# Feature-major operands for the output projection and the FFN: PE transposes replaced by 32×32 DVE block swaps with a DRAM quadrant exchange

A Trainium2 kernel in Tile, reviewed for correctness before it was run.

## The reference

~~~python
import jax, jax.numpy as jnp
from jax import lax
import numpy as np
D_MODEL = 2048
BATCH = 1
SEQ = 256
DEPTH = 1
DEC_BATCH = 8
DEC_SEQ = 16
PAST_LEN = 128
CHUNK = 64
N_HEADS = 8
HEAD_DIM = 128
ATT_W = N_HEADS * HEAD_DIM
D_CONV = D_MODEL // 2
CONV_W = 31
FFN_CONV_W = 3
D_FF = 5632
Q_BLOCK = 128
EPS = 1e-6
NEG_INF = -1e30
N_IN = 2 * D_CONV + 3 * ATT_W + N_HEADS + 2 * D_MODEL
kernel_name = "hybrid_conformer_fox_streaming_step"
def rmsnorm(x, g):
    xf = x.astype(jnp.float32)
    r = xf * lax.rsqrt(jnp.mean(xf * xf, axis=-1, keepdims=True) + EPS)
    return (r * g.astype(jnp.float32)).astype(x.dtype)
def layernorm(x, g, b):
    xf = x.astype(jnp.float32)
    mu = jnp.mean(xf, axis=-1, keepdims=True)
    xc = xf - mu
    r = xc * lax.rsqrt(jnp.mean(xc * xc, axis=-1, keepdims=True) + EPS)
    return (r * g.astype(jnp.float32) + b.astype(jnp.float32)).astype(x.dtype)
def causal_dwconv(x_ext, w, b):
    c = x_ext.shape[-1]
    y = lax.conv_general_dilated(
        x_ext, w[:, None, :].astype(x_ext.dtype), window_strides=(1,), padding="VALID",
        dimension_numbers=("NWC", "WIO", "NWC"), feature_group_count=c)
    return y + b.astype(y.dtype)
def fox_probs(s, bias, mask):
    return jax.nn.softmax(jnp.where(mask[None, None], s + bias, NEG_INF), axis=-1)
def fox_attention_prompt(q, k, v, logf):
    b, s, h, d = q.shape
    nb = s // Q_BLOCK
    scale = d ** -0.5
    c_t = jnp.transpose(jnp.cumsum(logf, axis=1), (0, 2, 1))
    qb = jnp.transpose(q.reshape(b, nb, Q_BLOCK, h, d), (1, 0, 2, 3, 4))
    cb = jnp.transpose(c_t.reshape(b, h, nb, Q_BLOCK), (2, 0, 1, 3))
    key_pos = jnp.arange(s)
    def block(args):
        i, qi, ci = args
        sc = jnp.einsum("bqhd,bkhd->bhqk", qi, k, preferred_element_type=jnp.float32) * scale
        bias = ci[..., :, None] - c_t[:, :, None, :]
        q_pos = i * Q_BLOCK + jnp.arange(Q_BLOCK)
        p = fox_probs(sc, bias, key_pos[None, :] <= q_pos[:, None])
        return jnp.einsum("bhqk,bkhd->bqhd", p.astype(v.dtype), v)
    o = lax.map(block, (jnp.arange(nb, dtype=jnp.int32), qb, cb))
    return jnp.transpose(o, (1, 0, 2, 3, 4)).reshape(b, s, h * d)
def fox_attention_sample(q, k, v, logf, past_k, past_v, past_logf):
    b, t, h, d = q.shape
    p_len = past_k.shape[1]
    scale = d ** -0.5
    kk = jnp.concatenate([past_k.astype(k.dtype), k], axis=1)
    vv = jnp.concatenate([past_v.astype(v.dtype), v], axis=1)
    lf = jnp.concatenate([past_logf.astype(jnp.float32), logf], axis=1)
    c_t = jnp.transpose(jnp.cumsum(lf, axis=1), (0, 2, 1))
    sc = jnp.einsum("bqhd,bkhd->bhqk", q, kk, preferred_element_type=jnp.float32) * scale
    bias = c_t[:, :, p_len:, None] - c_t[:, :, None, :]
    mask = jnp.arange(p_len + t)[None, :] <= (p_len + jnp.arange(t))[:, None]
    p = fox_probs(sc, bias, mask)
    o = jnp.einsum("bhqk,bkhd->bqhd", p.astype(vv.dtype), vv)
    return o.reshape(b, t, h * d)
def hybrid_layer(x, conv_buf, ffn_buf, attn_fn,
                 norm_mix_g, w_in, b_forget, conv_dw_w, conv_dw_b, conv_ln_g, conv_ln_b,
                 conv_pw_out, q_norm_g, k_norm_g, w_att_out, w_out,
                 norm_ffn_g, w_up, ffn_dw_w, ffn_dw_b, w_down):
    b, t, _ = x.shape
    h = rmsnorm(x, norm_mix_g)
    proj = h @ w_in
    o0 = 2 * D_CONV
    o1 = o0 + ATT_W
    o2 = o1 + ATT_W
    o3 = o2 + ATT_W
    o4 = o3 + N_HEADS
    o5 = o4 + D_MODEL
    glu_in = proj[..., :o0]
    q = proj[..., o0:o1].reshape(b, t, N_HEADS, HEAD_DIM)
    k = proj[..., o1:o2].reshape(b, t, N_HEADS, HEAD_DIM)
    v = proj[..., o2:o3].reshape(b, t, N_HEADS, HEAD_DIM)
    f_logit = proj[..., o3:o4]
    gate_a = jax.nn.sigmoid(proj[..., o4:o5])
    gate_b = jax.nn.sigmoid(proj[..., o5:])
    u = glu_in[..., :D_CONV] * jax.nn.sigmoid(glu_in[..., D_CONV:])
    ext = jnp.concatenate([conv_buf.astype(u.dtype), u], axis=1)
    z = layernorm(causal_dwconv(ext, conv_dw_w, conv_dw_b), conv_ln_g, conv_ln_b)
    a_out = (z * jax.nn.sigmoid(z)) @ conv_pw_out
    new_conv = ext[:, -(CONV_W - 1):]
    q = rmsnorm(q, q_norm_g)
    k = rmsnorm(k, k_norm_g)
    logf = jax.nn.log_sigmoid(f_logit.astype(jnp.float32) + b_forget.astype(jnp.float32))
    b_out = attn_fn(q, k, v, logf) @ w_att_out
    x = x + (gate_a * a_out + gate_b * b_out) @ w_out
    h2 = rmsnorm(x, norm_ffn_g)
    up = h2 @ w_up
    g_half = up[..., :D_FF]
    u_half = up[..., D_FF:]
    ext_f = jnp.concatenate([ffn_buf.astype(g_half.dtype), g_half], axis=1)
    gc = causal_dwconv(ext_f, ffn_dw_w, ffn_dw_b)
    x = x + (jax.nn.silu(gc) * u_half) @ w_down
    new_ffn = ext_f[:, -(FFN_CONV_W - 1):]
    return x, new_conv, new_ffn, k, v, logf
def setup_inputs(seed: int = 0) -> dict:
    key = jax.random.key(seed)
    ks = jax.random.split(key, 32)
    f32 = jnp.float32
    nrm = lambda k, shape, s: (jax.random.normal(k, shape, f32) * s)
    b_forget = (jnp.linspace(1.0, 6.0, N_HEADS, dtype=f32)[None, :]
                + nrm(ks[7], (DEPTH, N_HEADS), 0.1))
    return {
        "x_prompt": nrm(ks[0], (BATCH, SEQ, D_MODEL), 1.0),
        "x_sample": nrm(ks[1], (DEC_BATCH, DEC_SEQ, D_MODEL), 1.0),
        "cache_k": nrm(ks[2], (DEPTH, DEC_BATCH, PAST_LEN, N_HEADS, HEAD_DIM), 1.0),
        "cache_v": nrm(ks[3], (DEPTH, DEC_BATCH, PAST_LEN, N_HEADS, HEAD_DIM), 1.0),
        "cache_logf": jax.nn.log_sigmoid(b_forget[:, None, None, :]
                                          + nrm(ks[4], (DEPTH, DEC_BATCH, PAST_LEN, N_HEADS), 1.0)),
        "state_conv": nrm(ks[5], (DEPTH, DEC_BATCH, CONV_W - 1, D_CONV), 0.5),
        "state_ffn": nrm(ks[6], (DEPTH, DEC_BATCH, FFN_CONV_W - 1, D_FF), 1.0),
        "norm_mix_g": 1.0 + nrm(ks[8], (DEPTH, D_MODEL), 0.05),
        "w_in": nrm(ks[9], (DEPTH, D_MODEL, N_IN), D_MODEL ** -0.5),
        "b_forget": b_forget,
        "conv_dw_w": nrm(ks[10], (DEPTH, CONV_W, D_CONV), CONV_W ** -0.5),
        "conv_dw_b": nrm(ks[11], (DEPTH, D_CONV), 0.02),
        "conv_ln_g": 1.0 + nrm(ks[12], (DEPTH, D_CONV), 0.05),
        "conv_ln_b": nrm(ks[13], (DEPTH, D_CONV), 0.02),
        "conv_pw_out": nrm(ks[14], (DEPTH, D_CONV, D_MODEL), D_CONV ** -0.5),
        "q_norm_g": 1.0 + nrm(ks[15], (DEPTH, HEAD_DIM), 0.05),
        "k_norm_g": 1.0 + nrm(ks[16], (DEPTH, HEAD_DIM), 0.05),
        "w_att_out": nrm(ks[17], (DEPTH, ATT_W, D_MODEL), ATT_W ** -0.5),
        "w_out": nrm(ks[18], (DEPTH, D_MODEL, D_MODEL), D_MODEL ** -0.5),
        "norm_ffn_g": 1.0 + nrm(ks[19], (DEPTH, D_MODEL), 0.05),
        "w_up": nrm(ks[20], (DEPTH, D_MODEL, 2 * D_FF), D_MODEL ** -0.5),
        "ffn_dw_w": nrm(ks[21], (DEPTH, FFN_CONV_W, D_FF), FFN_CONV_W ** -0.5),
        "ffn_dw_b": nrm(ks[22], (DEPTH, D_FF), 0.02),
        "w_down": nrm(ks[23], (DEPTH, D_FF, D_MODEL), D_FF ** -0.5),
    }
def reference(x_prompt, x_sample, cache_k, cache_v, cache_logf, state_conv, state_ffn,
              norm_mix_g, w_in, b_forget, conv_dw_w, conv_dw_b, conv_ln_g, conv_ln_b,
              conv_pw_out, q_norm_g, k_norm_g, w_att_out, w_out,
              norm_ffn_g, w_up, ffn_dw_w, ffn_dw_b, w_down):
    bp = x_prompt.shape[0]
    xp = x_prompt
    xs = x_sample
    pk, pv, plf, pconv, pffn = [], [], [], [], []
    sk, sv, slf, sconv, sffn = [], [], [], [], []
    for l in range(DEPTH):
        weights = (norm_mix_g[l], w_in[l], b_forget[l], conv_dw_w[l], conv_dw_b[l],
                   conv_ln_g[l], conv_ln_b[l], conv_pw_out[l], q_norm_g[l], k_norm_g[l],
                   w_att_out[l], w_out[l], norm_ffn_g[l], w_up[l], ffn_dw_w[l], ffn_dw_b[l],
                   w_down[l])
        zero_conv = jnp.zeros((bp, CONV_W - 1, D_CONV), xp.dtype)
        zero_ffn = jnp.zeros((bp, FFN_CONV_W - 1, D_FF), xp.dtype)
        xp, c_p, f_p, k_p, v_p, lf_p = hybrid_layer(
            xp, zero_conv, zero_ffn, fox_attention_prompt, *weights)
        ck, cv, clf = cache_k[l], cache_v[l], cache_logf[l]
        attn_s = lambda q, k, v, lf, ck=ck, cv=cv, clf=clf: fox_attention_sample(q, k, v, lf, ck, cv, clf)
        xs, c_s, f_s, k_s, v_s, lf_s = hybrid_layer(
            xs, state_conv[l], state_ffn[l], attn_s, *weights)
        pk.append(k_p); pv.append(v_p); plf.append(lf_p); pconv.append(c_p); pffn.append(f_p)
        sk.append(k_s); sv.append(v_s); slf.append(lf_s); sconv.append(c_s); sffn.append(f_s)
    return (xp, xs,
            jnp.stack(pk), jnp.stack(pv), jnp.stack(plf), jnp.stack(pconv), jnp.stack(pffn),
            jnp.stack(sk), jnp.stack(sv), jnp.stack(slf), jnp.stack(sconv), jnp.stack(sffn))
_drawn_inputs = setup_inputs
def setup_inputs(seed=0):
    import zlib
    import numpy as np
    out = dict(_drawn_inputs(seed))
    spreads = {}
    factors = {'conv_dw_b': 3.81,
     'conv_ln_g': 2.827,
     'conv_ln_b': 7.848,
     'q_norm_g': 7.641,
     'ffn_dw_b': 5.864}
    for name, (base, spread) in spreads.items():
        noise = np.random.default_rng([zlib.crc32(name.encode()), seed]).standard_normal(out[name].shape)
        drawn = base * np.exp(spread * noise) if base else spread * noise
        out[name] = __import__('jax').numpy.asarray(drawn.astype(out[name].dtype))
    for name, factor in factors.items():
        out[name] = (out[name] * factor).astype(out[name].dtype)
    return out
~~~

## The kernel before

This version passed the check below.

Parts that the change does not touch are left out, as marked.

~~~python
from contextlib import ExitStack
import concourse.bass as bass
import concourse.tile as tile
from concourse import mybir
from concourse.masks import make_identity
from concourse._compat import with_exitstack
F32 = mybir.dt.float32
F32R = mybir.dt.float32r
AF = mybir.ActivationFunctionType
ALU = mybir.AluOpType
PSUM = bass.MemoryType.PSUM
ENG = mybir.EngineType
P = 128
DM = 2048
NT = 384
NTT = 3
H = 8
DC = 1024
CW = 31
DFF = 5632
EPS = 1e-6
NEG = -1e30
O_A, O_B, O_Q, O_K, O_V, O_GA, O_GB = 0, 1024, 2048, 3072, 4096, 5128, 7176
ATT_FIRST = 5
CONV_START = 56
CONV_RATE = ((CONV_START, 0.0), (176, 1.3), (240, 0.6), (1 << 20, 1.4))
LN_LAG = 4
SPLIT_AHEAD, EVAC_AHEAD = 150, 60
R_FFN, R_DWB, R_LNG, R_LNB, R_FDB, R_QG, R_N = 0, 16, 24, 32, 40, 84, 85
WARM, WARM_MID, WARM_END = 6, 2, 4
@with_exitstack
def hybrid_step(
    ctx: ExitStack,
    tc: tile.TileContext,
    x_prompt, x_sample, cache_k, cache_v, cache_logf, state_conv, state_ffn,
    norm_mix_g, w_in, b_forget, conv_dw_w, conv_dw_b, conv_ln_g, conv_ln_b,
    conv_pw_out, q_norm_g, k_norm_g, w_att_out, w_out,
    norm_ffn_g, w_up, ffn_dw_w, ffn_dw_b, w_down,
    y_prompt, y_sample, prompt_k, prompt_v, prompt_logf, prompt_conv, prompt_ffn,
    sample_k, sample_v, sample_logf, sample_conv, sample_ffn,
):
    nc = tc.nc
    def pool(name, side="left", bufs=1, space=None):
        kw = dict(name=name, bufs=bufs, reuse_waits="tile")
        if space is not None:
            kw["space"] = space
        else:
            kw["side"] = side
        cm = tc.tile_pool(**kw)
        p = cm.__enter__()
        return p, lambda: cm.__exit__(None, None, None)
    cp, close_cp = pool("consts")
    wp, close_wp = pool("weights")
    gp, close_gp = pool("acts")
    acc, close_acc = pool("acc", bufs=5, space=PSUM)
    misc, close_misc = pool("misc", bufs=3, space=PSUM)
    def acc_tile():
        return acc.tile([P, 512], F32, tag="acc", name="acc")
    def misc_tile():
        return misc.tile([P, 512], F32, tag="misc", name="misc")
    def f(ap):
        return ap.bitcast(F32)
    mm = nc.tensor.matmul
    tr = nc.tensor.transpose
    tt = nc.vector.tensor_tensor
    stt = nc.vector.scalar_tensor_tensor
    ts = nc.vector.tensor_scalar
    p_x0, close_x0 = pool("x0", side="left")
    xs = [p_x0.tile([P, NTT, 512], F32, name=f"xs{n}") for n in range(4)]
    xin = [x_prompt[0, 0:P, :], x_prompt[0, P:2 * P, :], x_sample.rearrange("b t d -> (b t) d")]
    newest = {}
    def queued(d, chain=True):
        e = d.ins.engine
        if chain and e in newest:
            tc.add_manual_dep(d.ins, newest[e], mybir.DependencyInfo(
                mybir.DependencyClass.NoSync, mybir.DependencyReason.DATA), reason="queue")
        newest[e] = d.ins.name
    def load_x(c, n, sample_queue=None):
        cs = slice(c * P, (c + n) * P)
        o = c % 4 * P
        queued(nc.sync.dma_start(xs[c // 4][:, 0:2, o:o + n * P],
                                 x_prompt[0, :, cs].rearrange("(t p) d -> p t d", p=P)))
        queued((sample_queue or nc.sync).dma_start(xs[c // 4][:, 2, o:o + n * P], xin[2][:, cs]))
    ident = cp.tile([P, P], F32, name="ident")
    make_identity(nc, ident[:])
    def newton_rsqrt(r, s, m):
        nc.scalar.activation(s, m, AF.Sqrt)
        nc.vector.reciprocal(r, s)
        tt(s, r, r, op=ALU.mult)
        tt(s, s, m, op=ALU.mult)
        ts(s, s, -0.5, 1.5, op0=ALU.mult, op1=ALU.add)
        tt(r, r, s, op=ALU.mult)
    def rsqrt(m, shape, p, tag):
        s = p.tile(shape, F32, tag=tag + "s", name=tag + "s")
        r = p.tile(shape, F32, tag=tag + "r", name=tag + "r")
        newton_rsqrt(r[:], s[:], m)
        return r
    def fetch(srcs, by_row=False):
        raw = wp.tile([P, 2, 512], F32, tag="raw", bufs=3, name="raw")
# ... lines 100 to 107 left out
    def split(raw, o, by_row=False):
        hi = wp.tile([P, 2, 512], F32R, tag="hi", bufs=2, name="hi")
        lo = wp.tile([P, 2, 512], F32R, tag="lo", bufs=2, name="lo")
# ... lines 111 to 121 left out
    V_COLS = [[(O_V + 344 * i, 344)] for i in range(3)]
    K_COLS = [[(O_K + 512 * i, 512)] for i in range(2)]
    Q_COLS = [[(O_Q + 512 * i, 512)] for i in range(2)]
    GLU_COLS = [[(O_B + 256 * g, 256), (O_A + 256 * g, 256)] for g in range(4)]
    GA_COLS = [[(O_GA + 512 * g, 512)] for g in range(4)]
    GB_COLS = [[(O_GB + 512 * g, 512)] for g in range(4)]
    N_COLS = [[(512 * g, 512)] for g in range(4)]
    FFN_PLAN = [("up", g) for g in range(5)] + [("down", (0, 1, 2, 3))]
# ... lines 130 to 150 left out
    x_left = list(range(4, 16, 2))
    def after(units, fn):
        later.append([units, fn])
    def ahead(n):
        while plan and len(ready) < n:
            with tc.high_priority(offset=SPLIT_AHEAD):
                if x_left and (len(plan) - v_last) in range(3, 14, 2):
                    load_x(x_left.pop(0), 2)
                ready.append(split(*fetch(plan.pop(0))))
    def grouped(tiles):
        def get(k):
            t = tiles[k // 4]
            return t[:, 0, k % 4, :], t[:, 1, k % 4, :]
        return get
    def tick(sides):
# ... lines 166 to 170 left out
        for g in sides:
            next(g, None)
    def gemm(jobs, sides=()):
        for js in jobs:
            js = js if isinstance(js, tuple) else (js,)
            for j in js:
                nb = 4 if j["kind"] == "A" else NTT
                j["ps"] = [(misc_tile if j is not js[0] and i == 2 else acc_tile)() for i in range(nb)]
            for j, k in [(j, k + i) for k in range(0, js[0]["nk"], 2) for j in js for i in range(2)]:
                nb, n, nk, ps = len(j["ps"]), j["n"], j["nk"], j["ps"]
                kk = k % 2
                if kk == 0:
                    ahead(2)
                    hi, lo = ready.pop(0)
                ah, al = j["act"](k)
                st, sp = k == 0, k == nk - 1
                for m in range(nb):
                    s = slice(m * P, (m + 1) * P)
                    if j["kind"] == "A":
                        o = ps[m][:, :NT]
                        mm(o, hi[:, kk, s], ah, start=st, stop=False)
                        mm(o, hi[:, kk, s], al, start=False, stop=False)
                        mm(o, lo[:, kk, s], ah, start=False, stop=sp)
                    else:
                        o = ps[m][:, :n]
                        mm(o, ah[:, s], hi[:, kk, :n], start=st, stop=False)
                        mm(o, ah[:, s], lo[:, kk, :n], start=False, stop=False)
                        mm(o, al[:, s], hi[:, kk, :n], start=False, stop=sp)
                if sp:
                    with tc.high_priority(offset=EVAC_AHEAD):
                        for m in range(nb):
                            j["evac"](m, ps[m])
                    if "done" in j:
                        j["done"]()
                tick(sides)
    def drain(g):
        for _ in g:
            pass
    def job(kind, nk, act, evac, n=512, done=None):
        d = dict(kind=kind, nk=nk, act=act, evac=evac, n=n)
        if done is not None:
            d["done"] = done
        return d
    hT = [gp.tile([P, 2, 4, NT], F32R, tag=f"G{g}", name=f"hT{g}") for g in range(4)]
    gm = cp.tile([P, 16], F32, name="gm")
    gm_row = p_x0.tile([16, P], F32, name="gm_row")
    ssx = p_x0.tile([P, NTT, 4], F32, name="ssx")
    junk = p_x0.tile([P, 512], F32, name="junk")
    def x_chunk(c):
        ps = misc_tile()
        for t in range(NTT):
            tr(ps[:, t * P:(t + 1) * P], xs[c // 4][:, t, c % 4 * P:(c % 4 + 1) * P], ident[:])
        g = gm[:, c:c + 1]
        hi, lo = hT[c // 4][:, 0, c % 4, :], hT[c // 4][:, 1, c % 4, :]
        nc.scalar.activation(hi, ps[:, :NT], AF.Identity, scale=g)
        stt(lo, ps[:, :NT], g, f(hi), op0=ALU.mult, op1=ALU.subtract)
    pe_order = tc.manual_schedule(engines={ENG.PE})
    pe_order.__enter__()
    with tc.manual_schedule(engines={ENG.SP, ENG.Activation, ENG.DVE}):
        nc.vector.memset(junk[:, 0:1], 0.0)
        nc.scalar.activation(junk[:, 1:2], junk[:, 0:1], AF.Identity)
        load_x(0, 1, nc.scalar)
        load_x(1, 1, nc.scalar)
        raws = [fetch(plan.pop(0), by_row=True)]
        raws.append(fetch(plan.pop(0)))
        load_x(2, 2)
        nc.scalar.dma_start(gm_row[:], norm_mix_g[0].rearrange("(c p) -> c p", p=P))
        warm = misc_tile()
        for i in range(WARM):
            mm(warm[:, :P], ident[:], ident[:], start=True, stop=True)
        pv = misc_tile()
        tr(pv[:, :16], gm_row[:], ident[:16, :16])
        nc.vector.tensor_copy(gm[:], pv[:, :16])
        x_chunk(0)
        for i in range(WARM_MID):
            mm(warm[:, :P], ident[:], ident[:], start=True, stop=True)
        x_chunk(1)
        for i in range(WARM_END):
            mm(warm[:, :P], ident[:], ident[:], start=True, stop=True)
        ready.append(split(*raws[0], by_row=True))
        ready.append(split(*raws[1]))
    rs1 = cp.tile([P, NTT], F32, name="rs1")
    rs1b = cp.tile([P, NT], F32, name="rs1b")
    def diagonals(p, r, tag):
        dg = p.tile([P, NTT, P], F32, tag=tag + "d", name=tag + "d")
        for t in range(NTT):
            ts(dg[:, t, :], ident[:], r[:, t:t + 1], None, op0=ALU.mult)
        return dg
    def over_partitions(dg, dst):
        ps = misc_tile()
        for t in range(NTT):
            mm(ps[:, t * P:(t + 1) * P], ones[:], dg[:, t, :], start=True, stop=True)
        nc.scalar.copy(dst, ps[:, :NT])
    p_sg, close_sg = pool("panels", side="right")
    def panels(name):
        return [p_sg.tile([P, NTT, 512], F32, tag=f"S{n}", name=f"{name}{n}") for n in range(4)]
    p_cv, close_cv = pool("conv", side="right")
    p_qkv, close_qkv = pool("qkv", side="right")
    vt = p_qkv.tile([P, NTT, 1032], F32, name="vt")
    kt = p_qkv.tile([P, NTT, 1024], F32, name="kt")
    qt = p_qkv.tile([P, NTT, 1024], F32, name="qt")
    vrow = p_x0.tile([P, P], F32, name="vrow")
# ... lines 273 to 276 left out
    kg = p_qkv.tile([P, P], F32, name="kg")
    nc.gpsimd.dma_start(kg[:], k_norm_g[0].partition_broadcast(P))
    bf = p_qkv.tile([P, H], F32, name="bf")
    nc.gpsimd.dma_start(bf[:], b_forget[0].partition_broadcast(P))
    ones = cp.tile([P, P], F32, name="ones")
    nc.gpsimd.memset(ones[:], 1.0)
    avg = cp.tile([P, P], F32, name="avg")
    nc.gpsimd.memset(avg[:], 1.0 / DC)
    gt = p_qkv.tile([P, P], F32, name="gt")
    nc.gpsimd.affine_select(out=gt[:], in_=ones[:], pattern=[[-1, P]], compare_op=ALU.is_ge, fill=0.0,
                            base=-1, channel_multiplier=1)
    uo = p_qkv.tile([P, 2 * P], F32, name="uo")
# ... lines 289 to 291 left out
    bm = p_qkv.tile([P, P], F32, name="bm")
# ... lines 293 to 296 left out
    mk = p_qkv.tile([P, 2, P], F32, name="mk")
# ... lines 298 to 305 left out
    col = cp.tile([P, R_N], F32, name="col")
    qgs = cp.tile([P, 1], F32, name="qgs")
# ... lines 308 to 312 left out
    def first_norm():
# ... lines 314 to 325 left out
        mt = p_x0.tile([P, NTT], F32, name="mt")
# ... lines 327 to 339 left out
    lg = p_qkv.tile([P, NTT, H], F32, name="lg")
    ssq = p_qkv.tile([P, 2, NTT, H], F32, name="ssq")
    def tok_evac(dst, c0, n, sq=None):
        def ev(t, ps):
# ... lines 344 to 347 left out
            if sq is not None:
                for i in range(n // P):
                    jk = p_qkv.tile([P, P], F32, tag="jk", bufs=2, name="jk")
# ... lines 351 to 356 left out
    ut = gp.tile([P, 8, NT], F32, tag="G4", name="ut")
    sgb = [None, None]
    def glu_evac(g):
        def ev(m, ps):
            if m < 2:
                sgb[m] = p_cv.tile([P, NT], F32, tag="sgb", bufs=2, name="sgb")
# ... lines 363 to 369 left out
    sm = p_cv.tile([P, NT], F32, name="sm")
    def conv():
        states, exts = {}, {}
        def load_state(c):
            states[c] = p_cv.tile([120, 2, P], F32, tag="sc", bufs=1, name="sc")
            nc.sync.dma_start(states[c][:], state_conv[0, :, :, c * P:(c + 1) * P]
                                  .rearrange("(i b) r p -> i (b r) p", i=2).rearrange("i r p -> r i p"))
        def fill(c):
            ext = exts[c] = p_cv.tile([P, 24, 46], F32, tag="ext", bufs=2, name="ext")
# ... lines 379 to 388 left out
            su = p_cv.tile([P, 2, P], F32, tag="su", bufs=1, name="su")
# ... lines 390 to 409 left out
        todo = [(c, w) for c in range(8) for w in range(CW)]
        done = due = 0
        for t in range(1 << 20):
            due += next(r for end, r in CONV_RATE if t < end)
            if t == CONV_START - 12:
                load_state(0)
            if t == CONV_START - 4:
                fill(0)
            while done < min(due, len(todo)):
                c, w = todo[done]
                tap(c, w)
                if w == 8 and c < 7:
                    load_state(c + 1)
                if w == 22 and c < 7:
                    fill(c + 1)
                done += 1
            if done == len(todo):
                return
            yield
    conv_steps = conv()
    cw = cp.tile([P, CW * 8], F32, name="cw")
    fw = cp.tile([P, 3 * 44], F32, name="fw")
    def weight_columns():
        for _ in range(24):
            yield
        cwr = p_x0.tile([124, 2, P], F32, name="cwr")
        nc.sync.dma_start(
            cwr[:], conv_dw_w[0].rearrange("w (c p) -> (w c) p", p=P).rearrange("(i r) p -> r i p", i=2))
        fwr = p_x0.tile([66, 2, P], F32, name="fwr")
        nc.sync.dma_start(
            fwr[:], ffn_dw_w[0].rearrange("w (c p) -> (w c) p", p=P).rearrange("(i r) p -> r i p", i=2))
        for _ in range(16):
            yield
        for i in range(2):
            ps = misc_tile()
            tr(ps[:, :124], cwr[:, i, :], ident[:124, :124])
            tr(ps[:, 128:128 + 66], fwr[:, i, :], ident[:66, :66])
            nc.vector.tensor_copy(cw[:, i * 124:(i + 1) * 124], ps[:, :124])
            nc.vector.tensor_copy(fw[:, i * 66:(i + 1) * 66], ps[:, 128:128 + 66])
            yield
    gemm([(v_jobs[0], v_jobs[1])] + [job("A", 16, ha, glu_evac(g)) for g in range(4)],
         [first_norm(), weight_columns(), conv_steps])
    close_x0()
    gemm([v_jobs[2]], [conv_steps])
    def tiny(name):
        return p_qkv.tile([P, NTT, H], F32, name=name)
    z, e, r, s2, pl = tiny("lz"), tiny("le"), tiny("lr"), tiny("ls"), tiny("lpoly")
    tt(z[:], vt[:, :, 1024:1032], bf[:].unsqueeze(1).to_broadcast([P, NTT, H]), op=ALU.add)
    stt(e[:].rearrange("p a b -> p (a b)"), z[:].rearrange("p a b -> p (a b)"), -1.0,
        z[:].rearrange("p a b -> p (a b)"), op0=ALU.mult, op1=ALU.max)
    nc.scalar.activation(e[:], e[:], AF.Exp, scale=-1.0)
    ts(r[:], e[:], 2.0, None, op0=ALU.add)
    nc.vector.reciprocal(r[:], r[:])
    tt(e[:], e[:], r[:], op=ALU.mult)
    tt(s2[:], e[:], e[:], op=ALU.mult)
    ts(pl[:], s2[:], 1.0 / 17.0, None, op0=ALU.mult)
    fl = lambda t: t[:].rearrange("p a b -> p (a b)")
    for n in (15, 13, 11, 9, 7, 5, 3):
        stt(fl(pl), fl(pl), 1.0 / n, fl(s2), op0=ALU.add, op1=ALU.mult)
    stt(fl(pl), fl(pl), 1.0, fl(e), op0=ALU.add, op1=ALU.mult)
    ts(z[:], z[:], 0.0, None, op0=ALU.min)
    stt(fl(lg), fl(pl), -2.0, fl(z), op0=ALU.mult, op1=ALU.add)
    nc.sync.dma_start(prompt_logf[0, 0].rearrange("(t p) h -> p t h", p=P), lg[:, 0:2, :])
    nc.sync.dma_start(sample_logf[0].rearrange("b t h -> (b t) h"), lg[:, 2, :])
    nc.sync.dma_start(prompt_v[0, 0].rearrange("(t p) h d -> p t (h d)", p=P), vt[:, 0:2, 0:1024])
    nc.sync.dma_start(sample_v[0].rearrange("b t h d -> (b t) (h d)"), vt[:, 2, 0:1024])
    p_dr, close_dr = pool("dram", space=bass.MemoryType.DRAM)
    p_b, close_b = pool("bias", side="right")
    lp = p_b.tile([P, 8, H], F32, name="lp")
    nc.sync.dma_start(lp[:], cache_logf[0].rearrange("b p h -> p b h"))
    c_dr = p_dr.tile([H, 3 * P], F32, name="c_dr")
    d_dr = p_dr.tile([64, P], F32, name="d_dr")
    def bias_rows():
        for _ in range(6):
            yield
        crow = p_b.tile([H, 3 * P], F32, name="crow")
        ps = misc_tile()
        mm(ps[:H, :2 * P], lg[:, 0, :], uo[:], start=True, stop=False)
        mm(ps[:H, P:2 * P], lg[:, 1, :], uo[:, :P], start=False, stop=True)
        nc.scalar.activation(crow[:, :2 * P], ps[:H, :2 * P], AF.Copy, scale=-1.0)
        ps = misc_tile()
        mm(ps[:H, :P], lg[:, 2, :], bm[:], start=True, stop=True)
        nc.scalar.activation(crow[:, 2 * P:], ps[:H, :P], AF.Copy, scale=-1.0)
        drow = p_b.tile([64, P], F32, name="drow")
        ps = misc_tile()
        mm(ps[:64, :P], lp[:].rearrange("p b h -> p (b h)"), gt[:], start=True, stop=True)
        nc.scalar.copy(drow[:], ps[:64, :P])
        nc.sync.dma_start(c_dr[:], crow[:])
        nc.sync.dma_start(d_dr[:], drow[:])
    def head_rsqrt(a):
        ssf = ssq[:, a].rearrange("p t h -> p (t h)")
        ts(ssf, ssf, 1.0 / P, EPS, op0=ALU.mult, op1=ALU.add)
        return rsqrt(ssf, [P, NTT * H], p_qkv, f"rq{a}")[:].rearrange("p (t h) -> p t h", t=NTT)
    gemm([job("B", 16, ha, tok_evac(kt, 512 * i, 512, 0)) for i in range(2)], [bias_rows(), conv_steps])
    close_b()
    rk = head_rsqrt(0)
    for t in range(NTT):
        k3 = kt[:, t, :].rearrange("p (h d) -> p h d", h=H)
        tt(k3, k3, rk[:, t, :].unsqueeze(2).to_broadcast([P, H, P]), op=ALU.mult)
        tt(k3, k3, kg[:].unsqueeze(1).to_broadcast([P, H, P]), op=ALU.mult)
    nc.sync.dma_start(prompt_k[0, 0].rearrange("(t p) h d -> p t (h d)", p=P), kt[:, 0:2, :])
    nc.sync.dma_start(sample_k[0].rearrange("b t h d -> (b t) (h d)"), kt[:, 2, :])
    gemm([job("B", 16, ha, tok_evac(qt, 512 * i, 512, 1)) for i in range(2)], [conv_steps])
    rq = head_rsqrt(1)
    for t in range(NTT):
        q3 = qt[:, t, :].rearrange("p (h d) -> p h d", h=H)
        tt(q3, q3, rq[:, t, :].unsqueeze(2).to_broadcast([P, H, P]), op=ALU.mult)
    p_att, close_att = pool("att", side="right")
    qz = [p_att.tile([P, 4, 2, 48], F32, name=f"qz{i}") for i in range(2)]
    pz = [p_att.tile([P, 4, 2, 48], F32, name=f"pz{i}") for i in range(2)]
    for t_ in qz + pz:
        nc.gpsimd.memset(t_[:], 0.0)
    def by_stream(ap):
        return ap.rearrange("p (g r t) -> p g r t", g=4, r=2)
    def padded(t_, b):
        r = b % 2
        return t_[:, b // 2].rearrange("p r x -> p (r x)")[:, 32 * r:32 * r + 32]
    kcs, vbs = {}, {}
    def load_k(h):
        kcs[h] = []
        for b2 in range(2):
            kc = p_att.tile([P, 4, P], F32, tag="kc", bufs=2, name="kc")
            nc.sync.dma_start(kc[:], cache_k[0, 4 * b2:4 * b2 + 4, :, h, :].rearrange("b p d -> p b d"))
            kcs[h].append(kc)
    def load_v(h):
        vc = p_att.tile([P, 8, P], F32, tag="vc", bufs=2, name="vc")
        nc.sync.dma_start(vc[:], cache_v[0, :, :, h, :].rearrange("b p d -> p b d"))
        bs = p_att.tile([P, 5 * P], F32, tag="bs", bufs=2, name="bs")
        nc.sync.dma_start(bs[:, 0:P], c_dr[h, 0:P].partition_broadcast(P))
        nc.sync.dma_start(bs[:, P:3 * P], c_dr[h, 0:2 * P].partition_broadcast(P))
        nc.sync.dma_start(bs[:, 4 * P:5 * P], c_dr[h, 2 * P:3 * P].partition_broadcast(P))
        nc.sync.dma_start(bs[:, 3 * P:4 * P], d_dr[:].rearrange("(b h) k -> b h k", h=H)[:, h:h + 1, :]
                          .to_broadcast([8, 16, P]))
# ... lines 543 to 547 left out
    def head_past_keys(d):
        kTs = p_att.tile([P, 8, P], F32, tag="kTs", bufs=1, name="kTs")
# ... lines 550 to 557 left out
    def head_operands(d):
        hs = d["hs"]
        d["vc"], d["bs"] = vbs[d["h"]]
        qT = p_att.tile([P, NT], F32, tag="qT", bufs=2, name="qT")
        kT = p_att.tile([P, NT], F32, tag="kT", bufs=2, name="kT")
# ... lines 563 to 572 left out
    def head_scores(d):
# ... lines 574 to 584 left out
        pr = p_att.tile([P, 5 * P], F32, tag="pr", bufs=2, name="pr")
        mx = p_att.tile([P, 9], F32, tag="mx", bufs=2, name="mx")
# ... lines 587 to 596 left out
    def head_probs(d):
        pr = d["pr"]
        pT = p_att.tile([P, 4, P], F32, tag="pT", bufs=2, name="pT")
# ... lines 600 to 607 left out
    def head_out(d):
# ... lines 609 to 615 left out
        on = p_att.tile([P, P], F32, tag="on", bufs=2, name="on")
# ... lines 617 to 627 left out
    def attention():
# ... lines 629 to 633 left out
        for t in range(max(at) + 1):
# ... lines 635 to 639 left out
            yield
    def sig_evac(dst, g):
        def ev(t, ps):
            nc.scalar.activation(dst[g][:, t, :], ps[:], AF.Sigmoid, scale=rs1[:, t:t + 1])
        return ev
# ... lines 645 to 653 left out
    aHL = [p_hl.tile([P, 2, 4, NT], F32R, name=f"aHL{i}") for i in range(2)]
    for h in range(H):
        v = qt[:, :, h * P:(h + 1) * P]
        hi, lo = (aHL[h // 4][:, i, h % 4, :].rearrange("p (t q) -> p t q", t=NTT) for i in range(2))
        nc.scalar.copy(hi, v)
        tt(lo, v, f(hi), op=ALU.subtract)
    close_qkv()
    p_zt, close_zt = pool("zt")
    zt = [p_zt.tile([P, 2, 4, NT], F32R, name=f"zt{i}") for i in range(2)]
    p_z, close_z = pool("z", side="right")
    sgB = [p_z.tile([P, NTT, 512], F32, name=f"sgB{n}") for n in range(4)]
    tc.keep_in_program_order(nc.gpsimd.dma_start(sample_conv[0, :, 0:14, :], state_conv[0, :, 16:30, :]))
    def layer_norm():
        la, lb = (p_cv.tile([P, 2, NT], F32, tag="ext", bufs=2, name=f"ln{i}") for i in range(2))
        mu, r = la[:, 0, :], la[:, 1, :]
        vr = p_cv.tile([P, NTT], F32, name="vr")
        ps = misc_tile()
        mm(ps[:, :NT], avg[:], sm[:], start=True, stop=True)
        nc.scalar.copy(mu, ps[:, :NT])
        yield
        yield
        for c in range(8):
            v, sq = ut[:, c, :], lb[:, c % 2, :]
            tt(v, v, mu, op=ALU.subtract)
            if c == 0:
                nc.scalar.activation(sm[:], v, AF.Square)
            else:
                nc.scalar.activation(sq, v, AF.Square)
                tt(sm[:], sm[:], sq, op=ALU.add)
            yield
        yield
        yield
        ps = misc_tile()
        for t in range(NTT):
            mm(ps[:, t:t + 1], sm[:, t * P:(t + 1) * P], avg[:, 0:1], start=True, stop=True)
# ... lines 689 to 696 left out
        for c in range(8):
            v = ut[:, c, :]
            tt(v, v, r, op=ALU.mult)
            nc.scalar.activation(v, v, AF.Silu, scale=col[:, R_LNG + c:R_LNG + c + 1],
                                 bias=col[:, R_LNB + c:R_LNB + c + 1])
            hi, lo = zt[c // 4][:, 0, c % 4, :], zt[c // 4][:, 1, c % 4, :]
            nc.scalar.copy(hi, v)
            tt(lo, v, f(hi), op=ALU.subtract)
            yield
            yield
# ... lines 707 to 711 left out
    def ao_evac(g):
        def ev(t, ps):
            b = sgB[g][:, t, :]
            tt(b, ps[:], b, op=ALU.mult)
        return ev
    ln_steps = conv_branch()
    gemm([j for g in range(4) for j in (job("B", 16, ha, sig_evac(sgB, g)), job("B", 8, grouped(aHL), ao_evac(g)))],
         [ln_steps])
    drain(ln_steps)
    mix = [gp.tile([P, 2, 4, NT], F32R, tag=f"G{g}", name=f"mix{g}") for g in range(4)]
    def pw_evac(g):
        def ev(t, ps):
            a, b = sgA[g][:, t, :], sgB[g][:, t, :]
            tt(a, ps[:], a, op=ALU.mult)
            tt(a, a, b, op=ALU.add)
        return ev
    def mix_chunk(c):
        ps = misc_tile()
        for t in range(NTT):
            tr(ps[:, t * P:(t + 1) * P], sgA[c // 4][:, t, c % 4 * P:(c % 4 + 1) * P], ident[:])
        hi, lo = mix[c // 4][:, 0, c % 4, :], mix[c // 4][:, 1, c % 4, :]
        nc.scalar.copy(hi, ps[:, :NT])
        tt(lo, ps[:, :NT], f(hi), op=ALU.subtract)
    def pw_done(g):
        def done():
            for m in range(4):
                after(3 + m, lambda c=4 * g + m: mix_chunk(c))
        return done
    gemm([job("B", 8, grouped(zt), pw_evac(g), done=pw_done(g)) for g in range(4)])
    close_z()
    close_zt()
    close_hl()
    close_cv()
    p_x2, close_x2 = pool("x2")
    xg = [p_x2.tile([P, 2, 4, NT], F32R, name=f"xg{g}") for g in range(4)]
    p_w, close_w = pool("norm2", side="right")
    ss2 = p_w.tile([P, NTT, 4], F32, name="ss2")
    r2 = p_w.tile([P, NTT], F32, name="r2")
    y = []
    def load_y():
        y.extend(panels("y"))
        for n in range(4):
            for t in range(NTT):
                nc.sync.dma_start(y[n][:, t, :], xin[t][:, n * 512:(n + 1) * 512])
    def wo_evac(n):
        def ev(t, ps):
            ys = y[n][:, t, :]
            tt(ys, ps[:], ys, op=ALU.add)
            jk = p_w.tile([P, 512], F32, tag="jk", bufs=1, name="jk2")
            nc.scalar.activation(jk[:], ys, AF.Square, accum_out=ss2[:, t, n:n + 1])
        return ev
    def x_chunk2(c):
        ps = misc_tile()
        for t in range(NTT):
            tr(ps[:, t * P:(t + 1) * P], y[c // 4][:, t, c % 4 * P:(c % 4 + 1) * P], ident[:])
        g = col[:, R_FFN + c:R_FFN + c + 1]
        hi, lo = xg[c // 4][:, 0, c % 4, :], xg[c // 4][:, 1, c % 4, :]
        nc.scalar.activation(hi, ps[:, :NT], AF.Identity, scale=g)
        stt(lo, ps[:, :NT], g, f(hi), op0=ALU.mult, op1=ALU.subtract)
    def wo_done(n):
        def done():
            for m in range(4):
                after(2 + 2 * m, lambda c=4 * n + m: x_chunk2(c))
            if n == 3:
                second_norm()
        return done
    def second_norm():
        m2 = p_w.tile([P, NTT], F32, name="m2")
        nc.vector.tensor_reduce(m2[:], ss2[:], axis=mybir.AxisListType.X, op=ALU.add)
        ts(m2[:], m2[:], 1.0 / DM, EPS, op0=ALU.mult, op1=ALU.add)
        newton_rsqrt(r2[:], p_w.tile([P, NTT], F32, name="r2s")[:], m2[:])
    after(8, load_y)
    gemm([job("B", 16, grouped(mix), wo_evac(n), done=wo_done(n)) for n in range(4)])
    p_f, close_f = pool("ffn")
    def block():
        return p_f.tile([P, NTT * 512], F32, tag="block", bufs=4, name="block")
    def swap_blocks(dst, src, q):
        nc.vector.transpose(dst.rearrange("p i q c -> p q i c"), src.rearrange("p (q i c) -> p q i c", q=q, i=4))
    def quadrants_out(src, n):
        d = p_dr.tile([4, 32, 4, n], F32, tag="turn", bufs=4, name="turn")
        for i in range(4):
            nc.sync.dma_start(d[:, :, i, :].rearrange("j r n -> r j n"),
                              src[32 * i:32 * i + 32, :].rearrange("r (j n) -> r j n", j=4))
        return d
    def quadrants_in(dst, d):
        nc.sync.dma_start(dst, d[:].rearrange("j r i n -> (j r) (i n)"))
    sft = p_f.tile([P, 44, 32], F32, name="sft")
    sf_rows = state_ffn[0].rearrange("b r f -> (b r) f")
    sr, sw = block()[:, :1408], block()[:, :1408]
    nc.gpsimd.memset(sr, 0.0)
    for i in range(4):
        nc.sync.dma_start(sr[32 * i:32 * i + 16, :], sf_rows[:, 1408 * i:1408 * (i + 1)])
    swap_blocks(sw.rearrange("p (i q c) -> p i q c", i=4, c=32), sr, 11)
    quadrants_in(sft[:].rearrange("p a c -> p (a c)"), quadrants_out(sw, 352))
    extf = [p_f.tile([P, 24, 18], F32, name=f"extf{m}") for m in range(4)]
    for m in range(4):
        nc.gpsimd.memset(extf[m][:, 0, 0:2], 0.0)
    xa = grouped(xg)
    acts, gates = {}, {}
    def natural(ap):
        return ap.rearrange("p (t i c) -> p i t c", t=NTT, i=4)
    class Turned:
        def __init__(self):
            self.rows, self.work = block(), block()
            w = self.work[:].rearrange("p (i t q c) -> p i t q c", i=4, t=NTT, c=32)
            self.w = [w[:, :, t] for t in range(NTT)]
        def evac(self, t, ps):
            rows = self.rows[:, 512 * t:512 * (t + 1)]
            nc.scalar.activation(rows, ps[:], AF.Identity, scale=r2[:, t:t + 1])
            swap_blocks(self.w[t], rows, 4)
        def moved(self):
            out = block()
            quadrants_in(out[:], quadrants_out(self.work[:], 384))
            return out[:].rearrange("p (a q c) -> p a q c", a=12, q=4)
    def up_g_done(g, box):
        def done():
            cs = slice(512 * g, 512 * (g + 1))
            rows = box[0].rows
            nc.sync.dma_start(prompt_ffn[0, 0, :, cs], rows[126:128, 512:1024])
            for r in range(2):
                nc.sync.dma_start(sample_ffn[0, :, r, cs], rows[14 + r::16, 1024:])
            gd = box[0].moved()
            def fill():
                for m in range(4):
                    c = 4 * g + m
                    e = extf[m]
                    nc.scalar.copy(e[:, :, 2:18].rearrange("p (a h) x -> p a h x", h=2),
                                   gd[:, :, m, :].rearrange("p a (h x) -> p a h x", h=2))
                    e5 = e[:].rearrange("p (i t h) x -> p i t h x", t=NTT, h=2)
                    nc.gpsimd.tensor_copy(e5[:, :, 2, :, 0:2],
                                          sft[:, c, 0:16].rearrange("p (i h r) -> p i h r", i=4, h=2))
                    nc.gpsimd.tensor_copy(e5[:, :, 0:2, 1, 0:2], e5[:, :, 0:2, 0, 16:18])
                    nc.gpsimd.tensor_copy(e5[:, 1:4, 0:2, 0, 0:2], e5[:, 0:3, 0:2, 1, 16:18])
                    nc.gpsimd.tensor_copy(e5[:, 0, 1, 0, 0:2], e5[:, 3, 0, 1, 16:18])
            after(3, fill)
            def taps():
                gcs = gates[g] = [p_f.tile([P, NT], F32, tag="gc", bufs=6, name="gc") for _ in range(4)]
                for w in range(3):
                    for m in range(4):
# ... lines 851 to 854 left out
                        if w == 0:
                            ts(o, v, wc, col[:, R_FDB + c:R_FDB + c + 1], op0=ALU.mult, op1=ALU.add)
                        else:
                            stt(o, v, wc, o, op0=ALU.mult, op1=ALU.add)
                for m in range(4):
                    nc.scalar.activation(gcs[m][:], gcs[m][:], AF.Silu)
            after(5, taps)
        return done
    def up_u_done(g, box):
        def done():
            ud = box[0].moved()
            acts[g] = gp.tile([P, 2, 4, NT], F32R, tag=f"G{g % 5}", name=f"act{g}")
            def product():
                for m in range(4):
                    a = p_f.tile([P, NT], F32, tag="ac", bufs=2, name="ac")
                    tt(a[:].rearrange("p (a c) -> p a c", c=32), ud[:, :, m, :],
                       gates[g][m][:].rearrange("p (a c) -> p a c", c=32), op=ALU.mult)
                    av = a[:].rearrange("p (i t c) -> p i t c", i=4, t=NTT)
                    hi, lo = natural(acts[g][:, 0, m, :]), natural(acts[g][:, 1, m, :])
                    nc.scalar.copy(hi, av)
                    tt(lo, av, f(hi), op=ALU.subtract)
            after(3, product)
        return done
    def up_jobs(g):
        def half(finish):
            box = []
            def ev(t, ps):
                if t == 0:
                    box.append(Turned())
                box[0].evac(t, ps)
            return job("B", 16, xa, ev, done=finish(g, box))
        return [half(up_g_done), half(up_u_done)]
    def down_jobs(gs, last):
        def evac(n):
            def ev(t, ps):
                ys = y[n][:, t, :]
                tt(ys, ps[:], ys, op=ALU.add)
                if last:
                    dst = [y_prompt[0, 0:P], y_prompt[0, P:2 * P], y_sample.rearrange("b t d -> (b t) d")][t]
                    nc.sync.dma_start(dst[:, n * 512:(n + 1) * 512], ys)
            return ev
        def act(k):
            return grouped([acts[g] for g in gs])(k)
        return [job("B", 4 * len(gs), act, evac(n)) for n in range(4)]
    for what, g in FFN_PLAN:
        gemm(up_jobs(g) if what == "up" else down_jobs(g, g[-1] == 10))
    pe_order.__exit__(None, None, None)
    close_f()
# ... lines 903 to 909 left out
    close_cp()
    close_dr()
_INS = ["x_prompt", "x_sample", "cache_k", "cache_v", "cache_logf", "state_conv", "state_ffn",
        "norm_mix_g", "w_in", "b_forget", "conv_dw_w", "conv_dw_b", "conv_ln_g", "conv_ln_b",
        "conv_pw_out", "q_norm_g", "k_norm_g", "w_att_out", "w_out",
        "norm_ffn_g", "w_up", "ffn_dw_w", "ffn_dw_b", "w_down"]
_OUTS = [((1, 256, 2048), "float32"), ((8, 16, 2048), "float32"),
# ... lines 917 to 920 left out
def kernel(**inputs):
# ... lines 922 to 928 left out
    for name in _INS:
        a = _np.ascontiguousarray(inputs[name])
        arrays[f"in_{name}_dram"] = a
        args.append(nc.dram_tensor(f"in_{name}_dram", a.shape, _mybir.dt.from_np(a.dtype), kind="ExternalInput").ap())
    for i, (shape, dtype) in enumerate(_OUTS):
        dt = _mybir.dt.from_np(_np.dtype(dtype))
        args.append(nc.dram_tensor(f"out_{i}_dram", shape, dt, kind="ExternalOutput").ap())
    with _tile.TileContext(nc) as tc:
        hybrid_step(tc, *args)
    r = _run(nc, [arrays], core_ids=[0])
    return tuple(r.results[0][f"out_{i}_dram"] for i in range(len(_OUTS)))
~~~

## The change

The gated mix and the second-norm input were turned to feature-major by TensorE transposes through PSUM. This version reuses the FFN's `Turned` path for both. VectorE swaps 32×32 blocks, DMAs exchange the quadrants through a DRAM tile, and ScalarE and VectorE split the result into hi and lo parts. TensorE is left to the matmuls, and the moves get scheduling priority through `MOVE_AHEAD`.

~~~diff
--- before.py
+++ after.py
@@ -24,9 +24,9 @@
 ATT_FIRST = 5
 CONV_START = 56
 CONV_RATE = ((CONV_START, 0.0), (176, 1.3), (240, 0.6), (1 << 20, 1.4))
 LN_LAG = 4
-SPLIT_AHEAD, EVAC_AHEAD = 150, 60
+SPLIT_AHEAD, EVAC_AHEAD, MOVE_AHEAD = 150, 60, 400
 R_FFN, R_DWB, R_LNG, R_LNB, R_FDB, R_QG, R_N = 0, 16, 24, 32, 40, 84, 85
 WARM, WARM_MID, WARM_END = 6, 2, 4
 @with_exitstack
 def hybrid_step(
@@ -202,8 +202,34 @@
                             j["evac"](m, ps[m])
                     if "done" in j:
                         j["done"]()
                 tick(sides)
+    p_dr, close_dr = pool("dram", space=bass.MemoryType.DRAM)
+    def swap_blocks(dst, src, q):
+        nc.vector.transpose(dst.rearrange("p i q c -> p q i c"), src.rearrange("p (q i c) -> p q i c", q=q, i=4))
+    def quadrants_out(src, n):
+        d = p_dr.tile([4, 32, 4, n], F32, tag="turn", bufs=4, name="turn")
+        with tc.high_priority(offset=MOVE_AHEAD):
+            for i in range(4):
+                nc.sync.dma_start(d[:, :, i, :].rearrange("j r n -> r j n"),
+                                  src[32 * i:32 * i + 32, :].rearrange("r (j n) -> r j n", j=4))
+        return d
+    def quadrants_in(dst, d):
+        with tc.high_priority(offset=MOVE_AHEAD):
+            nc.sync.dma_start(dst, d[:].rearrange("j r i n -> (j r) (i n)"))
+    class Turned:
+        def __init__(self, block, rows):
+            self.block, self.rows, self.work = block, rows, block()
+            w = self.work[:].rearrange("p (i t q c) -> p i t q c", i=4, t=NTT, c=32)
+            self.w = [w[:, :, t] for t in range(NTT)]
+        def swap(self, t):
+            swap_blocks(self.w[t], self.rows[:, t, :], 4)
+        def moved(self):
+            out = self.block()
+            quadrants_in(out[:], quadrants_out(self.work[:], 384))
+            return out[:].rearrange("p (i t q c) -> p i t q c", i=4, t=NTT, q=4)
+    def natural(ap):
+        return ap.rearrange("p (t i c) -> p i t c", t=NTT, i=4)
     def drain(g):
         for _ in g:
             pass
     def job(kind, nk, act, evac, n=512, done=None):
@@ -472,9 +498,8 @@
     nc.sync.dma_start(prompt_logf[0, 0].rearrange("(t p) h -> p t h", p=P), lg[:, 0:2, :])
     nc.sync.dma_start(sample_logf[0].rearrange("b t h -> (b t) h"), lg[:, 2, :])
     nc.sync.dma_start(prompt_v[0, 0].rearrange("(t p) h d -> p t (h d)", p=P), vt[:, 0:2, 0:1024])
     nc.sync.dma_start(sample_v[0].rearrange("b t h d -> (b t) (h d)"), vt[:, 2, 0:1024])
-    p_dr, close_dr = pool("dram", space=bass.MemoryType.DRAM)
     p_b, close_b = pool("bias", side="right")
     lp = p_b.tile([P, 8, H], F32, name="lp")
     nc.sync.dma_start(lp[:], cache_logf[0].rearrange("b p h -> p b h"))
     c_dr = p_dr.tile([H, 3 * P], F32, name="c_dr")
@@ -718,27 +743,32 @@
     gemm([j for g in range(4) for j in (job("B", 16, ha, sig_evac(sgB, g)), job("B", 8, grouped(aHL), ao_evac(g)))],
          [ln_steps])
     drain(ln_steps)
     mix = [gp.tile([P, 2, 4, NT], F32R, tag=f"G{g}", name=f"mix{g}") for g in range(4)]
-    def pw_evac(g):
+    p_m, close_m = pool("mixed", side="right")
+    def mix_block():
+        return p_m.tile([P, NTT * 512], F32, tag="block", bufs=2, name="block")
+    def pw_job(g):
+        box = []
         def ev(t, ps):
+            if t == 0:
+                box.append(Turned(mix_block, sgA[g]))
             a, b = sgA[g][:, t, :], sgB[g][:, t, :]
             tt(a, ps[:], a, op=ALU.mult)
             tt(a, a, b, op=ALU.add)
-        return ev
-    def mix_chunk(c):
-        ps = misc_tile()
-        for t in range(NTT):
-            tr(ps[:, t * P:(t + 1) * P], sgA[c // 4][:, t, c % 4 * P:(c % 4 + 1) * P], ident[:])
-        hi, lo = mix[c // 4][:, 0, c % 4, :], mix[c // 4][:, 1, c % 4, :]
-        nc.scalar.copy(hi, ps[:, :NT])
-        tt(lo, ps[:, :NT], f(hi), op=ALU.subtract)
-    def pw_done(g):
+            box[0].swap(t)
         def done():
+            d = box[0].moved()
+            def parts(m):
+                v = d[:, :, :, m, :]
+                hi, lo = natural(mix[g][:, 0, m, :]), natural(mix[g][:, 1, m, :])
+                nc.scalar.copy(hi, v)
+                tt(lo, v, f(hi), op=ALU.subtract)
             for m in range(4):
-                after(3 + m, lambda c=4 * g + m: mix_chunk(c))
-        return done
-    gemm([job("B", 8, grouped(zt), pw_evac(g), done=pw_done(g)) for g in range(4)])
+                after(3 + m // 2, lambda m=m: parts(m))
+        return job("B", 8, grouped(zt), ev, done=done)
+    gemm([pw_job(g) for g in range(4)])
+    close_m()
     close_z()
     close_zt()
     close_hl()
     close_cv()
@@ -752,50 +782,42 @@
         y.extend(panels("y"))
         for n in range(4):
             for t in range(NTT):
                 nc.sync.dma_start(y[n][:, t, :], xin[t][:, n * 512:(n + 1) * 512])
-    def wo_evac(n):
+    def block():
+        return p_w.tile([P, NTT * 512], F32, tag="block", bufs=4, name="block")
+    def wo_job(n):
+        box = []
         def ev(t, ps):
             ys = y[n][:, t, :]
+            if t == 0:
+                box.append(Turned(block, y[n]))
             tt(ys, ps[:], ys, op=ALU.add)
+            box[0].swap(t)
             jk = p_w.tile([P, 512], F32, tag="jk", bufs=1, name="jk2")
             nc.scalar.activation(jk[:], ys, AF.Square, accum_out=ss2[:, t, n:n + 1])
-        return ev
-    def x_chunk2(c):
-        ps = misc_tile()
-        for t in range(NTT):
-            tr(ps[:, t * P:(t + 1) * P], y[c // 4][:, t, c % 4 * P:(c % 4 + 1) * P], ident[:])
-        g = col[:, R_FFN + c:R_FFN + c + 1]
-        hi, lo = xg[c // 4][:, 0, c % 4, :], xg[c // 4][:, 1, c % 4, :]
-        nc.scalar.activation(hi, ps[:, :NT], AF.Identity, scale=g)
-        stt(lo, ps[:, :NT], g, f(hi), op0=ALU.mult, op1=ALU.subtract)
-    def wo_done(n):
         def done():
+            d = box[0].moved()
+            def parts(m):
+                v = d[:, :, :, m, :]
+                g = col[:, R_FFN + 4 * n + m:R_FFN + 4 * n + m + 1]
+                hi, lo = natural(xg[n][:, 0, m, :]), natural(xg[n][:, 1, m, :])
+                nc.scalar.activation(v, v, AF.Identity, scale=g)
+                nc.scalar.copy(hi, v)
+                tt(lo, v, f(hi), op=ALU.subtract)
             for m in range(4):
-                after(2 + 2 * m, lambda c=4 * n + m: x_chunk2(c))
+                after(3 + m // 2, lambda m=m: parts(m))
             if n == 3:
                 second_norm()
-        return done
+        return job("B", 16, grouped(mix), ev, done=done)
     def second_norm():
         m2 = p_w.tile([P, NTT], F32, name="m2")
         nc.vector.tensor_reduce(m2[:], ss2[:], axis=mybir.AxisListType.X, op=ALU.add)
         ts(m2[:], m2[:], 1.0 / DM, EPS, op0=ALU.mult, op1=ALU.add)
         newton_rsqrt(r2[:], p_w.tile([P, NTT], F32, name="r2s")[:], m2[:])
     after(8, load_y)
-    gemm([job("B", 16, grouped(mix), wo_evac(n), done=wo_done(n)) for n in range(4)])
+    gemm([wo_job(n) for n in range(4)])
     p_f, close_f = pool("ffn")
-    def block():
-        return p_f.tile([P, NTT * 512], F32, tag="block", bufs=4, name="block")
-    def swap_blocks(dst, src, q):
-        nc.vector.transpose(dst.rearrange("p i q c -> p q i c"), src.rearrange("p (q i c) -> p q i c", q=q, i=4))
-    def quadrants_out(src, n):
-        d = p_dr.tile([4, 32, 4, n], F32, tag="turn", bufs=4, name="turn")
-        for i in range(4):
-            nc.sync.dma_start(d[:, :, i, :].rearrange("j r n -> r j n"),
-                              src[32 * i:32 * i + 32, :].rearrange("r (j n) -> r j n", j=4))
-        return d
-    def quadrants_in(dst, d):
-        nc.sync.dma_start(dst, d[:].rearrange("j r i n -> (j r) (i n)"))
     sft = p_f.tile([P, 44, 32], F32, name="sft")
     sf_rows = state_ffn[0].rearrange("b r f -> (b r) f")
     sr, sw = block()[:, :1408], block()[:, :1408]
     nc.gpsimd.memset(sr, 0.0)
@@ -807,31 +829,16 @@
     for m in range(4):
         nc.gpsimd.memset(extf[m][:, 0, 0:2], 0.0)
     xa = grouped(xg)
     acts, gates = {}, {}
-    def natural(ap):
-        return ap.rearrange("p (t i c) -> p i t c", t=NTT, i=4)
-    class Turned:
-        def __init__(self):
-            self.rows, self.work = block(), block()
-            w = self.work[:].rearrange("p (i t q c) -> p i t q c", i=4, t=NTT, c=32)
-            self.w = [w[:, :, t] for t in range(NTT)]
-        def evac(self, t, ps):
-            rows = self.rows[:, 512 * t:512 * (t + 1)]
-            nc.scalar.activation(rows, ps[:], AF.Identity, scale=r2[:, t:t + 1])
-            swap_blocks(self.w[t], rows, 4)
-        def moved(self):
-            out = block()
-            quadrants_in(out[:], quadrants_out(self.work[:], 384))
-            return out[:].rearrange("p (a q c) -> p a q c", a=12, q=4)
     def up_g_done(g, box):
         def done():
             cs = slice(512 * g, 512 * (g + 1))
             rows = box[0].rows
-            nc.sync.dma_start(prompt_ffn[0, 0, :, cs], rows[126:128, 512:1024])
+            nc.sync.dma_start(prompt_ffn[0, 0, :, cs], rows[126:128, 1, :])
             for r in range(2):
-                nc.sync.dma_start(sample_ffn[0, :, r, cs], rows[14 + r::16, 1024:])
-            gd = box[0].moved()
+                nc.sync.dma_start(sample_ffn[0, :, r, cs], rows[14 + r::16, 2, :])
+            gd = box[0].moved().rearrange("p i t q c -> p (i t) q c")
             def fill():
                 for m in range(4):
                     c = 4 * g + m
                     e = extf[m]
@@ -861,9 +868,9 @@
             after(5, taps)
         return done
     def up_u_done(g, box):
         def done():
-            ud = box[0].moved()
+            ud = box[0].moved().rearrange("p i t q c -> p (i t) q c")
             acts[g] = gp.tile([P, 2, 4, NT], F32R, tag=f"G{g % 5}", name=f"act{g}")
             def product():
                 for m in range(4):
                     a = p_f.tile([P, NT], F32, tag="ac", bufs=2, name="ac")
@@ -879,10 +886,12 @@
         def half(finish):
             box = []
             def ev(t, ps):
                 if t == 0:
-                    box.append(Turned())
-                box[0].evac(t, ps)
+                    rows = block()[:].rearrange("p (t n) -> p t n", t=NTT)
+                    box.append(Turned(block, rows))
+                nc.scalar.activation(box[0].rows[:, t, :], ps[:], AF.Identity, scale=r2[:, t:t + 1])
+                box[0].swap(t)
             return job("B", 16, xa, ev, done=finish(g, box))
         return [half(up_g_done), half(up_u_done)]
     def down_jobs(gs, last):
         def evac(n):
~~~

## The check

The check is the build for the chip, then a run in the instruction-level simulator with its race detector on. The run must end, and the outputs must be finite and agree with the reference within bounds. The ways it can end:

A. it passes
B. a data race: two accesses to the same memory (SBUF, PSUM or DRAM) that nothing orders, a PSUM bank conflict among them
C. a semaphore race: a wait that different increments can meet, or an increment or clear that is not ordered with a wait and can change what the wait sees
D. deadlock or hang: instructions wait on each other for ever, whether the build finds the cycle, the simulator stops, or the run times out
E. NaN or inf turns up in an output or on the way
F. wrong values: finite, but they differ from the reference by more than the check allows
G. a read of memory that was never written or still holds another tile's data, or an access out of bounds
H. the build refuses the kernel: no space, an operand or instruction that the hardware rules do not allow, or a check of the builder such as low-precision accumulation
I. the chip stops the program with an error

## The review, before the run

**Layout.** `swap` gives work[32a+r, i, t, q, c] = rows[32a+c, t, 128q+32i+r]. `quadrants_out` and `quadrants_in` move this to out[32i+r, (a t q c)]. Partition 32i+r is therefore the feature inside chunk q, and the token is 128t+32a+c. `d[:, :, :, m, :]` has axes (a, t, c), which match `natural`, "p (t i c) -> p i t c". The scale column `R_FFN + 4 * n + m` is the old `R_FFN + c`. All 384 columns of hi and lo are written for each m.

**FFN users.** `rows[126:128, 1, :]` equals the old columns 512:1024, and `rows[14 + r::16, 2, :]` equals 1024 onward. "p i t q c -> p (i t) q c" merges strides 384 and 128, so it gives the old a=12 view.

**Uninitialised reads.** Three swaps fill all 1536 columns of `work` before `moved()`, and the four quadrant DMAs fill the whole `turn` tile. `y[n]` exists by then: `load_y` runs at tick 8 and the first wo evacuation comes after k=15.

**Operand rules.** The new operands have three free dims at most. Starts of the compute operands stay at partition 0, and in the mix and wo code PSUM appears only as one input of `tt`. The DVE transpose has the same form as in the passing FFN.

**Slots, `p_m` block, 2 bufs.** The order is work0, out0, work1, out1 and so on.
- work1 needs work0's four outgoing DMAs.
- out1 comes after the `parts` of g=0 in code order. These run at `after(3)` and `after(4)`, in the early ticks of job 1, before its evacuation at k=7. No cycle.

**Slots, `p_w` block, 4 bufs.**
- wo uses work and out per job; then come `sr`, `sw` and the FFN triples.
- `sr` takes work2's slot and `sw` takes out2's; both tiles finish during job 3.
- up0's rows take work3's slot and its work takes out3's or `sr`'s. The `parts` of n=3 run in the first FFN ticks, before up0's evacuation. No cycle.

**Order of mix and xg.** The `parts` of g=3 are traced at about k=1 and 2 of the first wo job, and `mix[3]` is read from k=12. `xg[3]` follows the same pattern in up0. Every write is traced before its read.

**Space.**
- In the mix phase hl, zt, z and mixed take 3×24576 + 12288 = 86016 bytes per partition above the shared pools.
- The attention phase, which built before, takes about 42.7K for qkv plus at least 44.1K for att, slightly more.
- The wo and FFN phases move the 24576-byte block from `p_f` to `p_w`, so the FFN total is unchanged.
- Some tiles are in omitted lines, so the margin is thin but plausible.

**Priority.** `MOVE_AHEAD` only reorders ready work. The reads of `work` and of `turn` remain tracked dependencies, and the issuing queue does not have to order them. The Trainium skill's "DMA: Bandwidth & Descriptors" page says a dependent DMA must wait on the earlier one's completion semaphore; Tile emits that wait, as it did in the FFN.

**PSUM.** Eight banks are allotted as before. The change only removes transpose users of `misc`.

**Numerics.** The gain is applied in fp32 before the split. hi and lo come from the same fp32 value, so precision matches the old path.

**Least trusted place.** `close_m()` follows `gemm([pw_job(g) for g in range(4)])`, but the g=3 callbacks are still in `later`. Only one tick follows the last `done()`, and the units are 3 and 4. All four `parts` of g=3 therefore read `d`, a `p_m` tile, after its pool has closed. The old `mix_chunk` read `sgA` from a pool that stays open.

Measured from the right end, `p_m` lies at about 65K to 77K. `p_w` ends near 51K and does not touch it. `p_f` on the left side probably does, and its early `extf` memsets could overwrite `out3`.

This is safe if a tile's release depends on all its accessors, those after the close included, with `reuse_waits="tile"` making the later tile wait. Releases are generated after tracing from all accessors, which favours safety. A builder check on closed pools would refuse the kernel, and a release fixed at the close would give a race or a stale read.

Chances: A 0.58, B 0.06, C 0.01, D 0.06, E 0.01, F 0.04, G 0.09, H 0.14, I 0.01.

Forecast: A

## The result

The version passed the check. It also gave the right result on a Trainium2 chip.

## An earlier try

An earlier version of this change was refused by the build:

~~~text
AssertionError: scalar_tensor_tensor: in1 lowers to [[3072, 128], [32, 4], [128, 3], [1, 32]], which has 3 free dimensions of more than one element; the compiler back end takes at most two besides the partition dimension (contiguous dimensions merge: slice or rearrange the operand so that they do, or issue one scalar_tensor_tensor per outer index) (the compiler back end: "ScalarTensorTensor instruction requires 2D or 3D inputs")
  line 205, in gemm: tick(sides)
  line 170, in tick: item[1]()
  line 807, in <lambda>: after(3 + m // 2, lambda m=m: parts(m))
  line 805, in parts: stt(lo, v, g, f(hi), op0=ALU.mult, op1=ALU.subtract)
~~~

From that version to this one:

~~~diff
--- before.py
+++ after.py
@@ -795,20 +795,21 @@
             box[0].swap(t)
             jk = p_w.tile([P, 512], F32, tag="jk", bufs=1, name="jk2")
             nc.scalar.activation(jk[:], ys, AF.Square, accum_out=ss2[:, t, n:n + 1])
         def done():
             d = box[0].moved()
             def parts(m):
                 v = d[:, :, :, m, :]
                 g = col[:, R_FFN + 4 * n + m:R_FFN + 4 * n + m + 1]
                 hi, lo = natural(xg[n][:, 0, m, :]), natural(xg[n][:, 1, m, :])
-                nc.scalar.activation(hi, v, AF.Identity, scale=g)
-                stt(lo, v, g, f(hi), op0=ALU.mult, op1=ALU.subtract)
+                nc.scalar.activation(v, v, AF.Identity, scale=g)
+                nc.scalar.copy(hi, v)
+                tt(lo, v, f(hi), op=ALU.subtract)
             for m in range(4):
                 after(3 + m // 2, lambda m=m: parts(m))
             if n == 3:
                 second_norm()
         return job("B", 16, grouped(mix), ev, done=done)
     def second_norm():
         m2 = p_w.tile([P, NTT], F32, name="m2")
         nc.vector.tensor_reduce(m2[:], ss2[:], axis=mybir.AxisListType.X, op=ALU.add)
         ts(m2[:], m2[:], 1.0 / DM, EPS, op0=ALU.mult, op1=ALU.add)
~~~

## Which parts matter

Each of these was run through the same check:

- the change without its part at lines 756 to 797 (from `def wo_evac(n):`) of the kernel before: passed the check

## Why

**Layout.** For token group a, `swap_blocks` gives work[32a+r, i, t, q, c] = rows[32a+c, t, 128q+32i+r]. `quadrants_out` writes feature group j and token group a to `d[:, :, i, :]`, and `quadrants_in` reads back "j r i n -> (j r) (i n)". Partition 32j+r of `out` then holds feature 32j+r of chunk q, and the free order is (a, t, q, c). `d[:, :, :, m, :]` is (a, t, c), which matches `natural`, "p (t i c) -> p i t c". Exchanging the two groupings would give finite wrong values (not run).

**Operand dims.** The earlier try decides this point. `natural(...)` lowers to [[32, 4], [128, 3], [1, 32]], which does not merge. The builder refused it as in1 of `scalar_tensor_tensor`, which takes at most two free dims. This version scales in place with `nc.scalar.activation(v, v, AF.Identity, scale=g)`. It then uses `nc.scalar.copy(hi, v)` and `tt(lo, v, f(hi), op=ALU.subtract)`. The FFN's `product` already ran the last two forms on `natural` views in the version that passed.

**Numerics.** The gain is rounded once into `v`, and hi and lo both come from that same fp32 value. Scaling straight into `hi` and subtracting the unscaled `v` would leave the gain out of lo's minuend (not run).

**DRAM round trip.** The four outgoing DMAs write one `turn` tile and one DMA reads it. Both name `d`, so Tile's dependency tracking orders them. `MOVE_AHEAD` changes priority, not dependencies.

**Slots.** The mix `block` tag has two slots, first written as work0, out0, work1, out1.
- work1 needs work0's outgoing DMAs, which are traced in job 0's `done()`.
- out1 comes after the `parts` of g=0 in code order. These are queued with `after(3 + m // 2, ...)`, and eight `tick` calls lie between job 0's `done()` and job 1's.

A delay longer than a job would put out0's readers after out1's first write in code order (not run). The `p_w` tag has four slots and 16-tick jobs, so it has more room. `sr`, `sw` and the FFN blocks then follow in the same tag. Their old pool `p_f` no longer holds that tag, so the FFN-phase total is unchanged.

**Write before read.** The `parts` of g=3 have delays 3 and 4, while `mix[3]` is first read at k=12 of a wo job, by `t = tiles[k // 4]`. `load_y` has delay 8 and its first user is the evacuation after k=15. The `tick` lines are left out, so the exact trip is not counted here.

**Reads after a close.** `close_m()` comes before the g=3 `parts`, which still read a `p_m` tile. The build accepted this and the race detector found nothing. The run without the part at lines 756 to 797 kept the mix code and the same late reads, and it passed too. Two passing schedules agree with releases that depend on all accessors, as Tile's release step states. Neither run shows whether a later pool landed on those bytes.

**What stays open.** No run has the wo part without the mix part. No run isolates `MOVE_AHEAD` or the slot counts. Space margins are known only to be sufficient.

## On a chip

The Trainium skill, "DMA: Bandwidth & Descriptors", says only the full completion semaphore guarantees that the read of `turn` finds the quadrant writes landed, not a shared queue. Here the version also gave the right result on a Trainium2 chip, so that run agrees with the simulator. Nothing shown says how many chip runs were made.

## The review in hindsight

The forecast was right. What carried it was deriving the layout index by index down to "(a, t, c), which match `natural`", together with the slot order set against the `after` delays.

One step was thinner than it looked: "The new operands have three free dims at most." That count does not decide legality, because the limit differs by instruction. The earlier try was refused with the same `natural` operand, because `scalar_tensor_tensor` takes two free dims. The line that answers it for hi and lo in `tt` is in the FFN's `product`, `tt(lo, av, f(hi), op=ALU.subtract)`, on `natural` views of the same form. The review cited FFN precedent for the DVE transpose but not for this.

Naming `close_m()` with callbacks still in `later` as the least trusted place was fair. The review gave the reason it could be safe, release after all accessors, and both passing runs agree with it.

## What to carry to other kernels

When a PE transpose is replaced by block swaps and DMAs, the consumers often receive a strided operand in place of a dense one. Check that operand against each instruction's own limit on free dims: here `scalar_tensor_tensor` was refused where `tensor_tensor` and ScalarE copies were accepted. When work is deferred by a tick count, list the slot order of its tiles and confirm that the last reader is traced before the slot's next first write and before any consumer of its result.
